# A change to a kernel

A Trainium2 kernel in Tile. Each change is traced through the code before it is run; then its result is given, and at the end why.

## The inputs

From the reference program:

~~~python
D_MODEL = 1024
BATCH = 1
SEQ = 256
DEPTH = 2
DEC_BATCH = 1
DEC_SEQ = 1024
PAST_LEN = 128
N_MIXERS = 2
N_GLA = (DEPTH + 1) // 2
N_SG = DEPTH // 2
GLA_HEADS = 4
GLA_DK = D_MODEL // 2
GLA_DV = D_MODEL
GLA_HK = GLA_DK // GLA_HEADS
GLA_HV = GLA_DV // GLA_HEADS
GLA_RANK = 16
GLA_TAU = 16.0
GLA_CHUNK = 64
SG_CHUNK = 128
SG_GROUPS = 4
SG_WIDTH = D_MODEL
SG_GD = SG_WIDTH // SG_GROUPS
FFN_HIDDEN = -(-8 * D_MODEL // 768) * 256
EPS = 1e-6
kernel_name = 'hybrid_gla_sgu_adaln_encoder'
_first_inputs = setup_inputs
_narrow_inputs = setup_inputs
~~~

The reference program's inputs, by name, type and shape:

~~~text
x_prompt: float32 [1, 256, 1024]
x_sample: float32 [1, 1024, 1024]
c_prompt: float32 [1, 1024]
c_sample: float32 [1, 1024]
norm_g: float32 [2, 4, 1024]
w_ada: float32 [2, 1024, 6144]
b_ada: float32 [2, 6144]
gla_w_in: float32 [1, 1024, 3072]
gla_w_gk1: float32 [1, 2, 1024, 16]
gla_w_gk2: float32 [1, 2, 16, 512]
gla_b_gk: float32 [1, 2, 512]
gla_g_head: float32 [1, 256]
gla_w_out: float32 [1, 1024, 1024]
sg_w_in: float32 [1, 1024, 2048]
sg_b_in: float32 [1, 2048]
sg_ln_g: float32 [1, 1024]
sg_ln_b: float32 [1, 1024]
sg_w_s: float32 [1, 4, 128, 128]
sg_b_s: float32 [1, 4, 128]
sg_w_out: float32 [1, 1024, 1024]
ffn_w_in: float32 [2, 1024, 5632]
ffn_w_out: float32 [2, 2816, 1024]
~~~

## The kernel

This version passes the check below. Parts that the changes do not touch are left out, as marked.

~~~python
from contextlib import ExitStack
import concourse.bass as bass
import concourse.tile as tile
from concourse import mybir
from concourse._compat import with_exitstack
from concourse.masks import make_identity
F32 = mybir.dt.float32
F32R = mybir.dt.float32r
U32 = mybir.dt.uint32
AF = mybir.ActivationFunctionType
ALU = mybir.AluOpType
PSUM = bass.MemoryType.PSUM
DRAM = bass.MemoryType.DRAM
D = 1024
KD = 8
NP = 256
NS = 1024
HID = 2816
NH = HID // 128
HEADS = 4
EPS = 1e-6
GELU_A = 0.7978845608028654
GELU_B = 0.044715 * GELU_A
BLK = {"A": 512, "B": 512, "C": 256}
COND = {"A": 0, "B": 0, "C": 1}
ORDER = ["C", "A", "B"]
DRING = 5
# ... lines 28 to 35 left out
):
    nc = tc.nc
    pe, act, dve, pool, dma = nc.tensor, nc.scalar, nc.vector, nc.gpsimd, nc.sync.dma_start
    const = ctx.enter_context(tc.tile_pool(name="const", bufs=1))
    hp = ctx.enter_context(tc.tile_pool(name="hp", bufs=1))
    rawp = ctx.enter_context(tc.tile_pool(name="rawp", bufs=3))
    up = ctx.enter_context(tc.tile_pool(name="up", bufs=DRING))
    psp = ctx.enter_context(tc.tile_pool(name="psp", bufs=1, space=PSUM))
    drp = ctx.enter_context(tc.tile_pool(name="drp", bufs=1, space=DRAM))
    uid = [0]
    def nm(s):
        uid[0] += 1
        return f"{s}_{uid[0]}"
    def ps_mm(wide=True):
        ps_mm.i += 1
        if wide and ps_mm.i % 5 >= 2:
            return ps_so()
        return psp.tile([128, 512], F32, tag="mm", bufs=2, name=nm("pmm"))
    ps_mm.i = 0
    def ps_ax():
        return psp.tile([128, 512], F32, tag="ax", bufs=3, name=nm("pax"))
    def ps_so():
        return psp.tile([128, 512], F32, tag="so", bufs=3, name=nm("pso"))
    ident = const.tile([128, 128], F32)
    make_identity(nc, ident)
    ones_d = const.tile([128, 128], F32)
    pool.memset(ones_d, 1.0 / D)
    eps_t = const.tile([128, 1], F32)
    pool.memset(eps_t, EPS)
    vec1 = const.tile([128, 98], F32)
    vec2 = const.tile([128, 96], F32)
    mods = [const.tile([128, 6, 2, 8], F32, name=nm("mods")) for _ in range(2)]
    sct = const.tile([128, 2, 8], F32)
    V_NG, V_GK, V_SGB, V_GH, V_C = 0, 64, 72, 80, 82
    hhi = {b: hp.tile([128, KD, n], F32R, name=nm("hhi" + b)) for b, n in BLK.items()}
    hlo = {b: hp.tile([128, KD, n], F32R, name=nm("hlo" + b)) for b, n in BLK.items()}
    x_dr = [{b: drp.tile([128, KD, n], F32, name=nm("xdr" + b)) for b, n in BLK.items()} for _ in range(4)]
    r_dr = [{b: drp.tile([128, 2, n], F32, name=nm("rdr" + b)) for b, n in BLK.items()} for _ in range(2)]
    og_dr = [{b: drp.tile([128, KD, n], F32, name=nm("ogdr" + b)) for b, n in BLK.items()} for _ in range(2)]
    class Units:
        def __init__(self):
            self.specs = []
            self.ready = []
            self.pos = 0
            self.extra = None
        def load(self):
            key, src, shape, extra = self.specs[self.pos]
            self.pos += 1
            raw = rawp.tile([128, 1024], F32, tag="raw", name=nm("raw"))
# ... lines 85 to 88 left out
            if extra:
                hi = self.extra.tile([128, 1024], F32R, tag="xhi", name=nm("xhi"))
                lo = self.extra.tile([128, 1024], F32R, tag="xlo", name=nm("xlo"))
            else:
                hi = up.tile([128, 1024], F32R, tag="uhi", name=nm("uhi"))
                lo = up.tile([128, 1024], F32R, tag="ulo", name=nm("ulo"))
            act.copy(hi, raw)
            dve.tensor_sub(lo, raw, hi.bitcast(F32))
            self.ready.append((key, hi, lo))
        def ahead(self, n):
            while len(self.ready) < n and self.pos < len(self.specs):
                self.load()
        def next(self, key, ahead=2):
            self.ahead(1)
            k, hi, lo = self.ready.pop(0)
            assert k == key, (k, key)
            self.ahead(ahead)
            return hi, lo
    units = Units()
    class Work:
        def __init__(self):
            self.q = []
            self.credit = 0.0
        def push(self, gen):
            self.q.append(gen)
            return gen
        def tick(self, us):
            self.credit += us
            while self.q and self.credit > 0:
                try:
                    self.credit -= next(self.q[0])
                except StopIteration:
                    self.q.pop(0)
            if not self.q:
                self.credit = 0.0
        def drain(self, gen=None):
            while self.q and (gen is None or gen in self.q):
                g = self.q.pop(0)
                for _ in g:
                    pass
                if g is gen:
                    break
            self.credit = 0.0
    vec = Work()
    fill = Work()
    def drain_with(gen, other):
        while gen in vec.q:
            vec.tick(1.0)
            if other is not None:
                next(other, None)
    def tick(us, rate=0.7):
        vec.tick(us * rate)
        fill.tick(us)
    def cols(w, m, width=128, k0=0, kn=KD):
        v = w.rearrange("(k p) m -> p k m", p=128)
        return v[:, k0 : k0 + kn, m : m + width]
    def spec_cols(key, w, c0):
        units.specs.append((key, cols(w, c0), 128, False))
    def spec_half(key, w, c0, i):
        units.specs.append((key, cols(w, c0, 256, 4 * i, 4), 256, False))
# ... lines 149 to 156 left out
    def spec_out(tag, w):
        for p in range(2):
            for m in range(8):
                spec_cols((tag, p, m), w, m * 128)
    def spec_ffn(L):
        for j in range(0, NH, 2):
            for jj in (j, j + 1):
                spec_cols(("a", L, jj), ffn_w_in[L], jj * 128)
                spec_cols(("b", L, jj), ffn_w_in[L], HID + jj * 128)
            for jj in (j, j + 1):
                units.specs.append((("o", L, jj), ffn_w_out[L][jj * 128 : (jj + 1) * 128, :], None, jj == j + 1))
# ... lines 168 to 177 left out
    def mm3(ps, w, blk):
        hi, lo = w
        seq = []
        for k in range(KD):
            c = slice(k * 128, (k + 1) * 128)
            seq += [
                (hi[:, c], hhi[blk][:, k, :]),
                (hi[:, c], hlo[blk][:, k, :]),
                (lo[:, c], hhi[blk][:, k, :]),
            ]
        for i, (l, r) in enumerate(seq):
            pe.matmul(ps, lhsT=l, rhs=r, start=(i == 0), stop=(i == len(seq) - 1))
# ... lines 190 to 202 left out
    def ada_group(L, g, wp, tag, nb, ahead=0):
        ps = ps_ax()
        pieces = [(k, hf) for k in range(KD) for hf in range(2)]
        raws = []
        def load(i):
            k, hf = pieces[i]
            raw = wp.tile([128, 1024], F32, tag=tag, bufs=nb, name=nm("wada"))
            c0 = g * 2048 + hf * 1024
            dma(out=raw, in_=w_ada[L, k * 128 : (k + 1) * 128, c0 : c0 + 1024])
            raws.append(raw)
        for i, (k, hf) in enumerate(pieces):
            while len(raws) <= min(i + ahead, len(pieces) - 1):
                load(len(raws))
            yield 2.6
            raw = raws[i]
            for q in range(2):
                p0 = 32 * (2 * hf + q)
                pe.matmul(
                    ps[p0 : p0 + 2, :], lhsT=sct[:, :, k], rhs=raw[:, q * 512 : (q + 1) * 512],
                    start=(k == 0), stop=(k == KD - 1), tile_position=(0, p0),
                )
        yield 2.6
        ada_rows = wp.tile([128, 1024], F32, tag=tag, bufs=nb, name=nm("adar"))
        pool.memset(ada_rows[:, 0:512], 0.0)
        for q in range(4):
            (act.copy if q % 2 else dve.tensor_copy)(ada_rows[32 * q : 32 * q + 2, 0:512], ps[32 * q : 32 * q + 2, :])
        pt = ps_ax()
        for j in range(4):
            pe.transpose(pt[:, j * 128 : (j + 1) * 128], ada_rows[:, j * 128 : (j + 1) * 128], ident)
        v = pt.rearrange("p (j q r) -> p q j r", j=4, q=4)
        md = mods[L]
        for vv in range(2):
            vec = 2 * g + vv
            bb = vec2[:, L * 48 + vec * 8 : L * 48 + vec * 8 + 8]
            for cd in range(2):
                dst = md[:, vec, cd, :]
                dve.tensor_tensor(
                    dst.rearrange("p (q j) -> p q j", q=2),
                    v[:, 2 * vv : 2 * vv + 2, :, cd],
                    bb.rearrange("p (q j) -> p q j", q=2), op=ALU.add,
                )
                ng = {1: 0, 2: 1, 4: 2, 5: 3}.get(vec)
                if ng is not None:
                    nv = vec1[:, V_NG + L * 32 + ng * 8 : V_NG + L * 32 + ng * 8 + 8]
                    if vec in (1, 4):
                        dve.scalar_tensor_tensor(out=dst, in0=dst, scalar=1.0, in1=nv, op0=ALU.add, op1=ALU.mult)
                    else:
                        dve.tensor_mul(dst, dst, nv)
    def sq_add(acc, a, k, p):
        n = a.shape[-1]
        if k == 0:
            act.activation(acc, a, AF.Square)
        else:
            sq = p.tile([128, n], F32, tag="sq", name=nm("sq"))
            act.activation(sq, a, AF.Square)
            dve.tensor_add(acc, acc, sq)
    def rstd_of(acc, n, p, ones=ones_d, exp=False):
        ms = ps_ax()[:, :n]
        pe.matmul(ms, lhsT=ones, rhs=acc, start=True, stop=True)
        return newton(ms, n, p, exp)
    def newton(ms, n, p, exp=False):
        r = p.tile([128, n], F32, tag="r", name=nm("r"))
        t = p.tile([128, n], F32, tag="t", name=nm("t"))
# ... lines 266 to 273 left out
        dve.tensor_mul(r, r, t)
        return r
    def col(md, v, cd, k):
        return md[:, v, cd, k : k + 1]
    def apply_norm(blk, L, first, xt, r, keep=None):
        n, cd, f = BLK[blk], COND[blk], BLK[blk] / 512
        md = mods[L]
        vsh, vsc = (0, 1) if first else (3, 4)
        last = None
        for k in range(KD):
            sh = col(md, vsh, cd, k)
            u = xt[:, k, :] if keep is None else keep.tile([128, n], F32, tag="u", name=nm("u"))
            dve.scalar_tensor_tensor(out=u, in0=xt[:, k, :], scalar=col(md, vsc, cd, k), in1=r, op0=ALU.mult, op1=ALU.mult)
            act.activation(hhi[blk][:, k, :], u, AF.Identity, bias=sh)
            yield 0.66 * f
            if last is not None:
                lo_part(blk, *last)
                yield 0.66 * f
            last = (k, u, sh)
        lo_part(blk, *last)
        yield 0.66 * f
    def lo_part(blk, k, u, sh):
        dve.scalar_tensor_tensor(
            out=hlo[blk][:, k, :], in0=u, scalar=sh, in1=hhi[blk][:, k, :].bitcast(F32), op0=ALU.add, op1=ALU.subtract,
        )
    def post_norm(blk, L, first, y, acc, xs, xd, p, acc2=None):
        n, cd, f = BLK[blk], COND[blk], BLK[blk] / 512
        md = mods[L]
        vg = 2 if first else 5
        kn = 512 // n
        pre = [load_piece(p, xs, blk, k) for k in (0, 1)]
        yield 2.0
        r = rstd_of(acc, n, p)
        yield 2.3 * f
        for k in range(KD):
            if k % kn == 0:
                xk = pre.pop(0)
                if k // kn + 2 < KD // kn:
                    pre.append(load_piece(p, xs, blk, k // kn + 2))
            dve.tensor_mul(y[:, k, :], y[:, k, :], r)
            yield 0.6 * f
            dve.scalar_tensor_tensor(
                out=y[:, k, :], in0=y[:, k, :], scalar=col(md, vg, cd, k), in1=xk[:, k % kn, :], op0=ALU.mult, op1=ALU.add
            )
            if xd is not None:
                dma(out=xd[blk][:, k, :], in_=y[:, k, :])
            yield 0.66 * f
            if acc2 is not None:
                sq_add(acc2, y[:, k, :], k, p)
                yield 0.6 * f
    def load_piece(p, src, blk, i):
        n = BLK[blk]
        kn = 512 // n
        t = p.tile([128, kn, n], F32, tag="xk", bufs=3, name=nm("xk"))
        dma(out=t, in_=src[blk][:, i * kn : (i + 1) * kn, :])
        return t
    def split_h(blk, k, a):
        act.copy(hhi[blk][:, k, :], a)
        dve.tensor_sub(hlo[blk][:, k, :], a, hhi[blk][:, k, :].bitcast(F32))
    gl1 = tc.tile_pool(name="gl1", bufs=1, reuse_waits="tile")
    g1p = gl1.__enter__()
    qs = {b: g1p.tile([128, n], F32, tag="q" + b, name=nm("q")) for b, n in BLK.items()}
    ks = {b: g1p.tile([128, n], F32, tag="k" + b, name=nm("k")) for b, n in BLK.items()}
    rr = {b: g1p.tile([128, n], F32R, tag="rr" + b, name=nm("rr")) for b, n in BLK.items()}
    with tc.tile_pool(name="st", bufs=1, reuse_waits="tile") as st:
        rows1 = st.tile([98, 128], F32)
        rows2 = st.tile([96, 128], F32)
        ngr = norm_g.rearrange("l s (k p) -> (l s k) p", p=128)
        dma(out=rows1[V_C : V_C + 8, :], in_=c_sample.rearrange("a (k p) -> (a k) p", p=128))
        dma(out=rows1[V_C + 8 : V_C + 16, :], in_=c_prompt.rearrange("a (k p) -> (a k) p", p=128))
        dma(out=rows1[V_NG : V_NG + 64, :], in_=ngr)
        dma(out=rows1[V_GK : V_GK + 8, :], in_=gla_b_gk[0].rearrange("e (h p) -> (e h) p", p=128))
        dma(out=rows1[V_SGB : V_SGB + 8, :], in_=sg_b_in[0, 0:1024].rearrange("(k p) -> k p", p=128))
        dma(out=rows1[V_GH : V_GH + 2, :], in_=gla_g_head[0].rearrange("(k p) -> k p", p=128))
        dma(out=rows2, in_=b_ada.rearrange("l (k p) -> (l k) p", p=128))
        pt = ps_ax()
        pe.transpose(pt[:, 0:98], rows1, ident[:98, :98])
        dve.tensor_copy(vec1, pt[:, 0:98])
        pt = ps_ax()
        pe.transpose(pt[:, 0:96], rows2, ident[:96, :96])
        dve.tensor_copy(vec2, pt[:, 0:96])
        act.activation(sct, vec1[:, V_C : V_C + 16].rearrange("p (c k) -> p c k", c=2), AF.Silu)
        xt = {}
        src = {"A": (x_sample[0], 0), "B": (x_sample[0], 512), "C": (x_prompt[0], 0)}
        def store_x(blk):
            for k in range(0, KD, 4):
                dma(out=x_dr[0][blk][:, k : k + 4, :], in_=xt[blk][:, k : k + 4, :])
        def load_x(blk, tiles=None):
            n = BLK[blk]
            if blk not in xt:
                xt[blk] = st.tile([128, KD, n], F32, tag="xt" + blk, name=nm("xt"))
            t = xt[blk]
            s, o = src[blk]
            for i in tiles or range(n // 128):
                a = rawp.tile([128, D], F32, tag="raw", name=nm("xtok"))
                dma(out=a, in_=s[o + i * 128 : o + (i + 1) * 128, :])
                for hf in range(2):
                    ps = ps_mm()
                    for j in range(4):
                        k = 4 * hf + j
                        pe.transpose(ps[:, j * 128 : (j + 1) * 128], a[:, k * 128 : (k + 1) * 128], ident)
                    (act.copy if hf or blk == "B" else dve.tensor_copy)(
                        t[:, 4 * hf : 4 * hf + 4, i * 128 : (i + 1) * 128], ps.rearrange("p (j t) -> p j t", j=4)
                    )
        class STP:
            def tile(self, shape, dt, tag, name):
                return st.tile(shape, dt, tag=tag, bufs=3 if tag == "r" else 2, name=name)
        stp = STP()
        accs = {}
        def norm_b():
            n = BLK["B"]
            acc = st.tile([128, n], F32, tag="accB", bufs=1, name=nm("acc"))
            for k in range(KD):
                sq_add(acc, xt["B"][:, k, :], k, stp)
                yield 0.6
            yield 0.6
            r = rstd_of(acc, n, stp)
            yield 2.3
            yield from apply_norm("B", 0, True, xt["B"], r, stp)
        def squares(blk):
            accs[blk] = st.tile([128, BLK[blk]], F32, tag="acc" + blk, bufs=1, name=nm("acc"))
            for k in range(KD):
                sq_add(accs[blk], xt[blk][:, k, :], k, stp)
        class ADP:
            i = 0
            def tile(self, shape, dt, tag, bufs, name):
                self.i += 1
                return up.tile(shape, dt, tag=("uhi", "ulo")[self.i % 2], name=name)
        rs = {}
        ada = ada_group(0, 0, ADP(), "wada", None)
        def ada_n(n):
            for _ in range(n):
                next(ada, None)
        g1hi = up.tile([128, 1024], F32R, tag="uhi", name=nm("g1hi"))
        raw = rawp.tile([128, 1024], F32, tag="raw", name=nm("raw"))
# ... lines 409 to 428 left out
        def gk1(blk):
# ... lines 430 to 435 left out
            tmp = stp.tile([128, n], F32, tag="sq", name=nm("g1t"))
# ... lines 437 to 442 left out
        def qk(blk, wq, wk, rate=0.7):
            n = BLK[blk]
            us_ = 5.2 * n / 512
            ps = ps_mm(False)[:, :n]
            mm3(ps, wq, blk)
            act.activation(qs[blk], ps, AF.Copy, scale=128.0 ** -0.5)
            tick(us_, rate)
            ps = ps_mm(False)[:, :n]
            mm3(ps, wk, blk)
            last_copy[0] = act.copy(ks[blk], ps)
            tick(us_, rate)
        wq, wk = units.next(("q", 0), 1), units.next(("k", 0), 0)
        for _ in apply_norm("C", 0, True, xt["C"], rs["C"], stp):
            pass
        gens = {"A": apply_norm("A", 0, True, xt["A"], rs["A"], stp), "B": norm_b()}
        for blk in ORDER:
# ... lines 459 to 470 left out
    with tc.tile_pool(name="gl", bufs=1, reuse_waits="tile") as gl:
        NTQ = 6
        w2hi = gl.tile([128, 512], F32R)
        w2lo = gl.tile([128, 512], F32R)
        ones_h = gl.tile([128, 128], F32)
        pool.memset(ones_h, 1.0 / 256)
        causal = gl.tile([128, 128], F32)
        pool.memset(causal, 1.0)
        pool.affine_select(out=causal, in_=causal, pattern=[[1, 128]], compare_op=ALU.is_ge, fill=0.0, base=0, channel_multiplier=-1)
        rmask = gl.tile([128, 512], F32)
        pool.memset(rmask, 1.0)
        pool.memset(rmask.rearrange("p (c j) -> p c j", j=64)[:, :, 0:1], 0.0)
        ngk = gl.tile([128, 8], F32)
        dve.tensor_scalar(ngk, vec1[:, V_GK : V_GK + 8], -1.0, None, ALU.mult)
        raw = rawp.tile([128, 1024], F32, tag="raw", name=nm("raw"))
# ... lines 486 to 491 left out
        def tq(n):
            return gl.tile([128, n], F32, tag="tq", bufs=NTQ, name=nm("tq"))
        vs = {}
        def vproj(blk, wv):
            nt = BLK[blk] // 128
            v = gl.tile([128, nt, 256], F32, tag="v" + blk, name=nm("v"))
            for i in range(0, nt, 2):
                ps = ps_mm(False)
                for s in range(2):
                    mm3_tok(ps[:, s * 256 : (s + 1) * 256], wv, blk, (i + s) * 128)
                dve.tensor_copy(v[:, i : i + 2, :].rearrange("p a b -> p (a b)"), ps)
                tick(5.2, 1.0)
            vs[blk] = v
        def prep(h, e, blk, out):
            n = BLK[blk]
            f = n / 512
            nt, nch = n // 128, n // 64
            z = ps_ax()[:, :n]
            c = slice(h * 128, (h + 1) * 128)
            b0 = 64 * e
            pe.matmul(z, lhsT=w2hi[b0 : b0 + 64, c], rhs=rr[blk][b0 : b0 + 64, :], start=True, stop=False)
            pe.matmul(z, lhsT=w2lo[b0 : b0 + 32, c], rhs=rr[blk][b0 : b0 + 32, :], start=False, stop=True)
            bg = vec1[:, V_GK + e * 4 + h : V_GK + e * 4 + h + 1]
            nbg = ngk[:, e * 4 + h : e * 4 + h + 1]
            t1, t2 = tq(n), tq(n)
            act.activation(t1, z, AF.Abs, bias=bg)
            act.activation(t2, z, AF.Relu, bias=nbg, scale=-1.0)
            act.activation(t1, t1, AF.Exp, scale=-1.0)
            act.activation(t1, t1, AF.Ln, bias=1.0)
            yield 1.5 * f
            dve.tensor_add(t2, t2, t1)
            rm = rmask[:, :n]
            v2 = t2.rearrange("p (c j) -> p c j", j=64)
            v1 = t1.rearrange("p (c j) -> p c j", j=64)
            if e == 0:
                dve.tensor_tensor_scan(t1, rm, t2, 0.0, ALU.mult, ALU.add)
                last = v1[:, :, 63:64]
            else:
                dve.tensor_tensor_scan(t1[:, ::-1], rm, t2[:, ::-1], 0.0, ALU.mult, ALU.add)
                last = v1[:, :, 0:1]
            dve.tensor_sub(v2, v1, last.to_broadcast([128, nch, 64]))
            dec = gl.tile([128, nch], F32, tag="dec", bufs=2, name=nm("dec"))
            act.activation(dec.unsqueeze(2), last, AF.Exp, scale=-1.0 / 16)
            dec2 = dec.rearrange("p (t c) -> p t c", c=2)
            dect = gl.tile([128, nt, 1], F32, tag="dect", bufs=3, name=nm("dect"))
            e1 = tq(n)
            act.activation(e1, t1, AF.Exp, scale=-1.0 / 16)
            act.activation(t1, t1, AF.Exp, scale=1.0 / 16)
            act.activation(t2, t2, AF.Exp, scale=1.0 / 16)
            yield 1.8 * f
            qx = gl.tile([128, nt, 192], F32, tag="qx", bufs=2, name=nm("qx"))
            kd = gl.tile([128, nt, 128], F32, tag="kd", bufs=2, name=nm("kd"))
            kx = gl.tile([128, nt, 3, 64], F32, tag="kx", bufs=2, name=nm("kx"))
            t3 = lambda a: a.rearrange("p (t c) -> p t c", c=128)
            t4 = lambda a: a.rearrange("p (t c j) -> p t c j", c=2, j=64)
            dve.tensor_mul(dect, dec2[:, :, 0:1], dec2[:, :, 1:2])
            q0 = 0 if e == 0 else 64
            dve.tensor_mul(qx[:, :, q0 : q0 + 128], t3(qs[blk]), t3(e1))
            dve.tensor_mul(kd, t3(ks[blk]), t3(t1))
            yield 1.2 * f
            dve.tensor_mul(kx[:, :, 0:3:2, :], t4(ks[blk]), t4(t2))
            i0, i1 = (0, 1) if e == 0 else (2, 0)
            dve.tensor_mul(kx[:, :, 1, :], kx[:, :, i0, :], dec2[:, :, i1 : i1 + 1].to_broadcast([128, nt, 64]))
            j0, j1 = (128, 0) if e == 0 else (0, 1)
            dve.tensor_mul(qx[:, :, j0 : j0 + 64], qx[:, :, 64:128], dec2[:, :, j1 : j1 + 1].to_broadcast([128, nt, 64]))
            out.append((qx, kd, kx, dect))
            yield 1.3 * f
        pbuf = {b: gl.tile([128, n], F32, tag="p" + b, name=nm("p")) for b, n in BLK.items()}
        state = {0: None, 1: None}
        os_ = {}
        def inter(qx, i):
            return qx[:, i, :].rearrange("p (c j) -> p c j", j=64)[:, 0:3:2, :]
        def step(h, e, blk, pr):
# ... lines 565 to 573 left out
            if e == 1:
                o = os_[blk] = gl.tile([128, 2, n], F32, tag="o" + blk, name=nm("o"))
# ... lines 576 to 579 left out
            kt = gl.tile([128, n], F32, tag="kt", bufs=2, name=nm("kt"))
# ... lines 581 to 600 left out
            for j, i in enumerate(tiles):
                S = state[e]
# ... lines 603 to 605 left out
                if not last:
                    pn = ps_so()[:, :256]
                    pe.matmul(pn, lhsT=kt[:, c0 : c0 + 128], rhs=vs[blk][:, i, :], start=True, stop=True)
                    Sn = gl.tile([128, 256], F32, tag=f"S{e}", bufs=2, name=nm("S"))
# ... lines 610 to 633 left out
        class TQP:
            def tile(self, shape, dt, tag, name):
                return tq(shape[1])
        tqp = TQP()
        r_done = set()
        def rproj(h, pairs):
            ws = {}
            for d, blk in pairs:
                if d not in ws:
                    ws[d] = units.next(("r", h, d))
                n = BLK[blk]
                ps = ps_mm(False)[:, :n]
                hi, lo = ws[d]
                for k in range(KD):
                    c = slice(k * 128, (k + 1) * 128)
                    pe.matmul(ps, lhsT=hi[:, c], rhs=hhi[blk][:, k, :], start=(k == 0), stop=False)
                    pe.matmul(ps, lhsT=hi[:, c], rhs=hlo[blk][:, k, :], start=False, stop=False)
                    pe.matmul(ps, lhsT=lo[:, c], rhs=hhi[blk][:, k, :], start=False, stop=(k == KD - 1))
                    yield 0.65 * n / 512
                t = tq(n)
                dve.tensor_copy(t, ps)
                dma(out=r_dr[h % 2][blk][:, d, :], in_=t)
                if d == 1:
                    r_done.add((h, blk))
        def head_norm(blk):
            n = BLK[blk]
            f = n / 512
            o = os_[blk]
            acc = tq(n)
            for d in range(2):
                sq_add(acc, o[:, d, :], d, tqp)
            r = rstd_of(acc, n, tqp, ones=ones_h, exp=True)
            yield 3.0 * f
            for d in range(2):
                dve.tensor_mul(o[:, d, :], o[:, d, :], r)
                yield 0.6 * f
        last_silu = [None]
        def log_exp_set(after):
            with tc.issue_after(after.ins):
                act.preload_act_table_set("natural_log_exp_and_others")
        def head_gate(h, blk):
            n = BLK[blk]
            f = n / 512
            o = os_[blk]
            gs = []
            for d in range(2):
                g = tq(n)
                dma(out=g, in_=r_dr[h % 2][blk][:, d, :])
                gs.append(g)
            yield 0.1
            for d, g in enumerate(gs):
                last_silu[0] = act.activation(g, g, AF.Silu)
                dve.scalar_tensor_tensor(
                    out=o[:, d, :], in0=o[:, d, :], scalar=vec1[:, V_GH + d : V_GH + d + 1], in1=g, op0=ALU.mult, op1=ALU.mult,
                )
                if h < 3:
                    dma(out=og_dr[0][blk][:, 2 * h + d, :], in_=o[:, d, :])
                else:
                    split_h(blk, 6 + d, o[:, d, :])
                    if d == 1 and blk != "B":
                        log_exp_set(last_silu[0])
                yield 0.9 * f
        def old_heads(blk):
            n = BLK[blk]
            kn = 512 // n
            def ld(i):
                a = tq(512).rearrange("p (k n) -> p k n", k=kn)
                dma(out=a, in_=og_dr[0][blk][:, i * kn : (i + 1) * kn, :])
                return a
            pre = [ld(0)]
            yield 0.3
            for i in range(6 // kn):
                if i + 1 < 6 // kn:
                    pre.append(ld(i + 1))
                a = pre.pop(0)
                for j in range(kn):
                    split_h(blk, i * kn + j, a[:, j, :])
                    yield 0.6 * n / 512
        STEPS = [(1, "C"), (1, "B"), (1, "A"), (0, "C"), (0, "A"), (0, "B")]
        RATES = (
            {1: {"C": 2.2, "B": 1.0, "A": 1.0}, 0: {"C": 2.2, "A": 0.9, "B": 0.9}},
            {1: {"C": 1.9, "B": 1.2, "A": 1.2}, 0: {"C": 1.5, "A": 0.6, "B": 0.6}},
        )
        for h in range(HEADS):
            if h > 0:
                wq, wk = units.next(("q", h), 1), units.next(("k", h))
                for blk in ORDER:
                    qk(blk, wq, wk)
                vec.drain()
            preps = []
            log_exp_set((last_copy if h == 0 else last_silu)[0])
            vec.push(prep(h, *STEPS[0], preps))
            vec.push(prep(h, *STEPS[1], preps))
            vec.tick(0.1)
            wv = [units.next(("v", h, i), 2 - i) for i in range(2)]
            if h in (1, 2):
                fill.push(ada_group(0, h, rawp, "raw", 3))
            for blk in ORDER:
                vproj(blk, wv)
            vec.drain()
            fill.drain()
            pairs = [(d, b) for b in ORDER for d in range(2)] if h == 3 else [(d, b) for d in range(2) for b in ORDER]
            fill.push(rproj(h, pairs))
            for i, (e, blk) in enumerate(STEPS):
                nxt_prep = prep(h, *STEPS[i + 1], preps) if 0 < i < len(STEPS) - 1 else iter(())
                next(nxt_prep, None)
                ny = BLK[blk] // 128
                rate = RATES[h == 3][e][blk]
                for y, us_ in enumerate(step(h, e, blk, preps.pop(0))):
                    fill.tick(rate * (2.0 if y == 0 else 0.75 if ny == 4 else 0.5) if ny == 4 else rate * (1.2 if y == 0 else 0.9))
                    if y > 0:
                        next(nxt_prep, None)
                    if ny == 2 and y == 2:
                        next(nxt_prep, None)
                    if e == 0:
                        vec.tick(1.8 if h < 3 or blk != "A" else 1.0)
                for _ in nxt_prep:
                    pass
                if h == 3:
                    if e == 0:
                        vec.push(head_norm(blk))
                        vec.push(head_gate(h, blk))
                    if i >= 2 and i != 4:
                        ob = {2: "C", 3: "A", 5: "B"}[i]
                        while (3, ob) not in r_done:
                            fill.tick(1.0)
                        vec.push(old_heads(ob))
                elif e == 0:
                    vec.push(head_norm(blk))
            fill.drain()
            if h == 3:
                units.ahead(4)
                break
            for blk in ORDER:
                vec.push(head_gate(h, blk))
        vec.drain()
    gl1.__exit__(None, None, None)
    yp = ctx.enter_context(tc.tile_pool(name="yp", bufs=1, reuse_waits="tile"))
    bt = ctx.enter_context(tc.tile_pool(name="bt", bufs=2, reuse_waits="tile"))
    def ytile(blk):
        return yp.tile([128, KD, BLK[blk]], F32, tag="y" + blk, name=nm("y"))
    def acc_tile(blk):
        return bt.tile([128, BLK[blk]], F32, tag="acc" + blk, bufs=1, name=nm("acc"))
    def out_proj(tag, L, xs, xd):
        gens = {}
        for p, blks in enumerate((["C", "A"], ["B"])):
            ys = {b: ytile(b) for b in blks}
            acc = {b: acc_tile(b) for b in blks}
            if p == 0:
                order = [(m, "C") for m in range(4)] + [(m, "A") for m in range(4)]
                order += [(m, b) for m in range(4, 8) for b in blks]
            else:
                order = [(m, "B") for m in range(8)]
            w = {}
            for m, b in order:
                if m not in w:
                    w[m] = units.next((tag, p, m), 1 if p == 0 and m < 4 else 2)
                ps = ps_mm()[:, : BLK[b]]
                mm3(ps, w[m], b)
                act.copy(ys[b][:, m, :], ps)
                sq_add(acc[b], ys[b][:, m, :], m, bt)
                tick(5.2 * BLK[b] / 512, 0.9)
            if p == 0:
                vec.drain()
                units.ahead(2)
            for b in blks:
                gens[b] = boundary(b, L, True, ys[b], acc[b], xs, xd)
                if p == 0:
                    vec.push(gens[b])
        return gens
    def boundary(blk, L, first, y, acc, xs, xd):
        if xd is None:
            yield from post_norm(blk, L, first, y, acc, xs, xd, bt)
            return
        acc2 = acc_tile(blk)
        yield from post_norm(blk, L, first, y, acc, xs, xd, bt, acc2)
        yield 1.5
        r = rstd_of(acc2, BLK[blk], bt)
        yield 2.3 * BLK[blk] / 512
        yield from apply_norm(blk, L if first else L + 1, not first, y, r)
    def ffn(L, gens_in, fp, done):
        units.extra = fp
        ys, acc = {}, {}
        for j in range(0, NH, 2):
# ... lines 818 to 820 left out
            for ib, blk in enumerate(order):
                n = BLK[blk]
                us_ = 5.2 * n / 512
                if j == 0:
                    ada = None
                    if L == 0 and blk == "B":
                        ada = ada_group(1, 0, rawp, "raw", 3, 2)
                    drain_with(gens_in[blk], ada)
                    if ada is not None:
                        fill.push(ada)
                    if blk == "A":
                        vec.push(gens_in["B"])
                    ys[blk] = ytile(blk)
                if last:
                    acc[blk] = acc_tile(blk)
                gs = []
                for jj in range(2):
                    if ib == 0:
                        ua.append(units.next(("a", L, j + jj), 2 if jj == 0 else 1))
                        ub.append(units.next(("b", L, j + jj), 2 if jj == 0 else 1))
                    pa = ps_mm()[:, :n]
                    mm3(pa, ua[jj], blk)
                    s = bt.tile([128, n], F32, tag="sq", name=nm("s"))
                    act.activation(s, pa, AF.Silu)
                    tick(us_, 0.95 if j == 0 else 0.7)
                    pb = ps_mm()[:, :n]
                    mm3(pb, ub[jj], blk)
                    dve.tensor_mul(s, s, pb)
                    g = fp.tile([128, 2, n], F32R, tag=f"g{n}", bufs=3 if n == 512 else 2, name=nm("g"))
                    act.copy(g[:, 0, :], s)
                    dve.tensor_sub(g[:, 1, :], s, g[:, 0, :].bitcast(F32))
                    gs.append(g)
                    tick(us_, 0.95 if j == 0 else 0.7)
                if ib == 0:
                    uo.append(units.next(("o", L, j), 1))
                    uo.append(units.next(("o", L, j + 1), 0))
                pss = {}
                def part(m, jj):
                    c = slice(m * 128, (m + 1) * 128)
                    if jj == 0:
                        pss[m] = ps_mm()[:, :n]
                    ps = pss[m]
                    hi, lo = uo[jj]
                    g = gs[jj]
                    pe.matmul(ps, lhsT=hi[:, c], rhs=g[:, 0, :], start=(jj == 0), stop=False)
                    pe.matmul(ps, lhsT=hi[:, c], rhs=g[:, 1, :], start=False, stop=False)
                    pe.matmul(ps, lhsT=lo[:, c], rhs=g[:, 0, :], start=False, stop=(jj == 1))
                NF = 4
                for m in range(NF):
                    part(m, 0)
                for m in range(8):
# ... lines 872 to 875 left out
                    if j == 0:
                        act.copy(yk, pss[m])
                    else:
                        dve.tensor_add(yk, yk, pss[m])
                    if last:
                        sq_add(acc[blk], yk, m, bt)
                    tick(us_ / 4, 0.95 if j == 0 else 0.7)
                if last:
                    done(blk, ys[blk], acc[blk])
            if j == 2 and L == 0:
                fill.drain()
            units.ahead(4 if not last else 3)
    gens = out_proj("go", 0, x_dr[0], x_dr[1])
    units.ahead(3)
    nxt = {}
    def ffn0_done(blk, y, acc):
        nxt[blk] = boundary(blk, 0, False, y, acc, x_dr[1], x_dr[2])
        if blk != "B":
            vec.push(nxt[blk])
    with tc.tile_pool(name="f0", bufs=1, reuse_waits="tile") as fp:
        ffn(0, gens, fp, ffn0_done)
    with tc.tile_pool(name="sg", bufs=1, reuse_waits="tile") as sg:
        def bc_row(src_row, n):
            t = sg.tile([128, n], F32, tag="bc", bufs=2, name=nm("bc"))
            dma(out=t, in_=src_row.partition_broadcast(128))
            return t
        bv = bc_row(sg_b_in[0, 1024:2048], 1024)
        lng = bc_row(sg_ln_g[0], 1024)
        bsb = sg.tile([128, 4, 128], F32)
        dma(out=bsb.rearrange("p g t -> p (g t)"), in_=sg_b_s[0].rearrange("g t -> (g t)").partition_broadcast(128))
        wst = sg.tile([128, 4, 128], F32)
        eps4 = sg.tile([128, 1], F32)
        pool.memset(eps4, 4.0 * EPS)
        def gelu2(x, out):
            w = x.shape[-1]
            t = bt.tile([128, w], F32, tag="sq", name=nm("ge"))
            act.activation(t, x, AF.Square, scale=GELU_B**0.5)
            dve.scalar_tensor_tensor(out=t, in0=t, scalar=GELU_A, in1=x, op0=ALU.add, op1=ALU.mult)
            act.activation(t, t, AF.Tanh)
            dve.scalar_tensor_tensor(out=out, in0=t, scalar=1.0, in1=x, op0=ALU.add, op1=ALU.mult)
        vv = {}
        def sv_proj(g, blk, wv, rate=0.55):
            nt = BLK[blk] // 128
            if blk not in vv:
                vv[blk] = ytile(blk).rearrange("p k n -> p (k n)").rearrange("p (t d) -> p t d", d=1024)
            v = vv[blk]
            for i in range(0, nt, 2):
                ps = ps_mm()
                for s in range(2):
                    mm3_tok(ps[:, s * 256 : (s + 1) * 256], wv, blk, (i + s) * 128)
                dve.tensor_add(
                    v[:, i : i + 2, g * 256 : (g + 1) * 256], ps.rearrange("p (t d) -> p t d", t=2),
                    bv[:, g * 256 : (g + 1) * 256].unsqueeze(1).to_broadcast([128, 2, 256]),
                )
                tick(5.2, rate)
        mvs, bns = {}, {}
        def gelu_v(blk, half):
            v = vv[blk]
            nt = BLK[blk] // 128
            if half == 0:
                bns[blk] = sg.tile([128, nt, 2, 6], F32, tag="bn" + blk, bufs=1, name=nm("bn"))
            for i in range(nt):
                a = v[:, i, half * 512 : (half + 1) * 512]
                gelu2(a, a)
                yield 1.3
                dve.bn_stats(bns[blk][:, i, half, :], a)
                yield 0.6
        def ln_stats(blk):
            nt = BLK[blk] // 128
            mv = sg.tile([128, nt, 2], F32, tag="mv" + blk, bufs=1, name=nm("mv"))
            for i in range(nt):
                dve.bn_aggr(mv[:, i, :], bns[blk][:, i, :, :])
            rs = sg.tile([128, nt, 1], F32, tag="rs" + blk, bufs=1, name=nm("rs"))
            tt = sg.tile([128, nt, 1], F32, tag="tt", bufs=2, name=nm("tt"))
# ... lines 950 to 957 left out
        def ln_apply(blk, half, lnb):
            v = vv[blk]
            mv, rs = mvs[blk]
            c = slice(half * 512, (half + 1) * 512)
            for i in range(BLK[blk] // 128):
                dve.scalar_tensor_tensor(out=v[:, i, c], in0=v[:, i, c], scalar=mv[:, i, 0:1], in1=lng[:, c], op0=ALU.subtract, op1=ALU.mult)
                dve.scalar_tensor_tensor(out=v[:, i, c], in0=v[:, i, c], scalar=rs[:, i, :], in1=lnb[:, c], op0=ALU.mult, op1=ALU.add)
                yield 1.3
        us = {}
        def u_pre(m, blk, w):
            n = BLK[blk]
            ps = ps_mm()[:, :n]
            mm3(ps, w, blk)
            u = sg.tile([128, n], F32, tag="u" + blk, bufs=2, name=nm("u"))
            act.activation(u, ps, AF.Identity, bias=vec1[:, V_SGB + m : V_SGB + m + 1])
            us[m, blk] = u
        def u_gelu(m):
            for blk in ORDER:
                gelu2(us[m, blk], us[m, blk])
                yield 1.3 * BLK[blk] / 512
        w_u0 = units.next(("su", 0), 2)
        w01 = [[units.next(("sv", g, i), 2 - i if g == 0 else 1 - i) for i in range(2)] for g in range(2)]
        for blk in ORDER:
            ada = ada_group(1, 1, rawp, "raw", 3, 2) if blk == "B" else None
            drain_with(nxt[blk], ada)
            if ada is not None:
                fill.push(ada)
                fill.push(ada_group(1, 2, rawp, "raw", 3))
            if blk == "A":
                vec.push(nxt["B"])
            u_pre(0, blk, w_u0)
            tick(5.2 * BLK[blk] / 512, 0.8)
            for g in range(2):
                sv_proj(g, blk, w01[g], 0.8)
        raw = rawp.tile([128, 1024], F32, tag="raw", name=nm("raw"))
        dma(out=raw[:, 0:512].rearrange("p (g s) -> p g s", g=4), in_=sg_w_s[0].rearrange("g t s -> t g s"))
        pw = ps_ax()
        for g in range(4):
            pe.transpose(pw[:, g * 128 : (g + 1) * 128], raw[:, g * 128 : (g + 1) * 128], ident)
        dve.tensor_copy(wst.rearrange("p g t -> p (g t)"), pw)
        for blk in ORDER:
            vec.push(gelu_v(blk, 0))
        vec.push(u_gelu(0))
        w23 = [[units.next(("sv", g, i), 2 - i if g == 2 else 1 - i) for i in range(2)] for g in (2, 3)]
        for ib, blk in enumerate(ORDER):
            for g in (2, 3):
                sv_proj(g, blk, w23[g - 2], 0.8)
            vec.push(gelu_v(blk, 1))
            vec.push(ln_stats(blk))
            if ib == 0:
                pass
        lnb = bc_row(sg_ln_b[0], 1024)
        for half in range(2):
            for blk in ORDER:
                vec.push(ln_apply(blk, half, lnb))
        def u_proj(m, blk, w):
            u_pre(m, blk, w)
            u = us[m, blk]
            gelu2(u, u)
            tick(5.2 * BLK[blk] / 512, 0.7)
        def spatial(m, blk, spill=True):
            n = BLK[blk]
            nt = n // 128
            g = m // 2
            ps = ps_ax()[:, :n]
            for i in range(nt):
                pe.matmul(ps[:, i * 128 : (i + 1) * 128], lhsT=vv[blk][:, i, m * 128 : (m + 1) * 128], rhs=wst[:, g, :], start=True, stop=True)
            t = bt.tile([128, n], F32, tag="t", name=nm("sp"))
            dve.tensor_add(
# ... lines 1027 to 1031 left out
            if spill:
                dma(out=og_dr[1][blk][:, m, :], in_=u)
        def reload(blk):
            n = BLK[blk]
            kn = 512 // n
            pre = [load_piece(bt, og_dr[1], blk, 0)]
            yield 0.3
            for i in range(6 // kn):
                if i + 1 < 6 // kn:
                    pre.append(load_piece(bt, og_dr[1], blk, i + 1))
                a = pre.pop(0)
                for j in range(kn):
                    split_h(blk, i * kn + j, a[:, j, :])
                    yield 0.6 * n / 512
        def tail(blk):
            for m in (6, 7):
                spatial(m, blk, spill=False)
                split_h(blk, m, us[m, blk])
                yield 2.0 * BLK[blk] / 512
        for m in range(1, 6):
            w = units.next(("su", m))
            if m == 1:
                for blk in ORDER:
                    u_pre(1, blk, w)
                    tick(5.2 * BLK[blk] / 512, 1.0)
                while len(vec.q) > 3:
                    vec.drain(vec.q[0])
                vec.q.insert(0, u_gelu(1))
            else:
                for blk in ORDER:
                    u_proj(m, blk, w)
            if m == 2:
                vec.drain(vec.q[0]) if len(vec.q) > 3 else None
            if m == 5:
                vec.drain()
            for blk in ORDER:
                spatial(m - 1, blk)
        for blk in ORDER:
            spatial(5, blk)
        w67 = [units.next(("su", m)) for m in (6, 7)]
        for blk in ORDER:
            for m in (6, 7):
                u_proj(m, blk, w67[m - 6])
            vec.push(reload(blk))
            vec.push(tail(blk))
        vec.drain()
        fill.drain()
    gens = out_proj("so", 1, x_dr[2], x_dr[3])
    units.ahead(3)
    with tc.tile_pool(name="f1", bufs=1, reuse_waits="tile") as fp:
        dst = {"A": (y_sample[0], 0), "B": (y_sample[0], 512), "C": (y_prompt[0], 0)}
        def emit(blk, y, i, ot, hf):
            d, o = dst[blk]
            ps = ps_mm()
            for j in range(4):
                pe.transpose(ps[:, j * 128 : (j + 1) * 128], y[:, hf * 4 + j, i * 128 : (i + 1) * 128], ident)
            (act.copy if hf else dve.tensor_copy)(ot[:, hf * 512 : (hf + 1) * 512], ps)
        def rows_out(blk, y):
            d, o = dst[blk]
            for i in range(BLK[blk] // 128):
                ot = rawp.tile([128, D], F32, tag="raw", name=nm("ot"))
                for hf in range(2):
                    emit(blk, y, i, ot, hf)
                    yield 0.4
                dma(out=d[o + i * 128 : o + (i + 1) * 128, :], in_=ot)
        def finish_c(y, acc):
            g = post_norm("C", 1, False, y, acc, x_dr[3], None, bt)
            d, o = dst["C"]
            ots = [rawp.tile([128, D], F32, tag="raw", name=nm("ot")) for _ in range(2)]
            for hf in range(2):
                for _ in range(10 if hf == 0 else 20):
                    yield next(g, 0.0)
                for i, ot in enumerate(ots):
                    emit("C", y, i, ot, hf)
                    dma(out=d[o + i * 128 : o + (i + 1) * 128, hf * 512 : (hf + 1) * 512], in_=ot[:, hf * 512 : (hf + 1) * 512])
        fin = {}
        def ffn1_done(blk, y, acc):
            fin[blk] = y
            if blk == "C":
                vec.push(rows_out("B", fin["B"]))
                vec.push(finish_c(y, acc))
                return
            vec.push(post_norm(blk, 1, False, y, acc, x_dr[3], None, bt))
            if blk == "B":
                vec.push(rows_out("A", fin["A"]))
        ffn(1, gens, fp, ffn1_done)
        vec.drain()
_INS = [
    "x_prompt", "x_sample", "c_prompt", "c_sample", "norm_g", "w_ada", "b_ada",
    "gla_w_in", "gla_w_gk1", "gla_w_gk2", "gla_b_gk", "gla_g_head", "gla_w_out",
    "sg_w_in", "sg_b_in", "sg_ln_g", "sg_ln_b", "sg_w_s", "sg_b_s", "sg_w_out",
    "ffn_w_in", "ffn_w_out",
]
_OUTS = [((1, 256, 1024), "float32"), ((1, 1024, 1024), "float32")]
def kernel(**inputs):
    import numpy as _np
    import concourse.bacc as _bacc
    import concourse.tile as _tile
    from concourse import mybir as _mybir
    from concourse.bass_utils import run_bass_kernel_spmd as _run
    nc = _bacc.Bacc("TRN2", target_bir_lowering=False, num_devices=1, dynamic_dma_scratch_size=1024)
    arrays, args = {}, []
    for name in _INS:
        a = _np.ascontiguousarray(inputs[name])
        arrays[f"in_{name}_dram"] = a
        args.append(nc.dram_tensor(f"in_{name}_dram", a.shape, _mybir.dt.from_np(a.dtype), kind="ExternalInput").ap())
    for i, (shape, dtype) in enumerate(_OUTS):
        dt = _mybir.dt.from_np(_np.dtype(dtype))
        args.append(nc.dram_tensor(f"out_{i}_dram", shape, dt, kind="ExternalOutput").ap())
    with _tile.TileContext(nc) as tc:
        encoder_kernel(tc, *args)
    r = _run(nc, [arrays], core_ids=[0])
    return tuple(r.results[0][f"out_{i}_dram"] for i in range(len(_OUTS)))
~~~

## The check

Each version is built for the chip and then run in the instruction-level simulator with its race detector on. The run must end, and the outputs must be finite and agree with the reference within bounds. A version can fail by a data race, a semaphore race, a deadlock, NaN or inf, wrong values, a read of memory that it has not written, or a refusal by the build. The simulator fills memory that was never written with NaN and refuses most reads of bytes that still belong to an earlier tile. Tile gives a tile its slot at its first write; tiles of one tag take their slots in the order in which the code first writes them, while other ready work may be reordered; a deadlock over slots is found when the kernel is built. The race detector takes semaphore waits and drains, with what follows from them, as order. Queue order serves between TensorE's matmuls and transposes, except in the row-tile case below; on another engine it does not order a compute instruction's write after an earlier compute instruction's read, whatever the distance. It also counts as data races, when nothing orders them, two engines on one PSUM bank and 32-partition quadrant, reads included; two matmuls from different row tiles of one tiling mode into one bank and quadrant; and two Pool instructions in which different Q7 cores both read or both write the same 16 partitions, the cores being counted from each operand's start partition. A wait on an engine's compute instruction covers its earlier compute instructions. Most reads of SBUF or PSUM bytes last written under another tensor's name are refused, padding included.

## Change 1, to the kernel above

~~~diff
--- before.py
+++ after.py
@@ -296,20 +296,23 @@
         dve.scalar_tensor_tensor(
             out=hlo[blk][:, k, :], in0=u, scalar=sh, in1=hhi[blk][:, k, :].bitcast(F32), op0=ALU.add, op1=ALU.subtract,
         )
-    def post_norm(blk, L, first, y, acc, xs, xd, p, acc2=None):
+    def post_norm(blk, L, first, y, acc, xs, xd, p, acc2=None, pre=None):
         n, cd, f = BLK[blk], COND[blk], BLK[blk] / 512
         md = mods[L]
         vg = 2 if first else 5
         kn = 512 // n
-        pre = [load_piece(p, xs, blk, k) for k in (0, 1)]
+        if pre is None:
+            pre = [load_piece(p, xs, blk, k) for k in (0, 1)]
+        loaded = len(pre)
         yield 2.0
         r = rstd_of(acc, n, p)
         yield 2.3 * f
         for k in range(KD):
             if k % kn == 0:
                 xk = pre.pop(0)
-                if k // kn + 2 < KD // kn:
-                    pre.append(load_piece(p, xs, blk, k // kn + 2))
+                if loaded < KD // kn:
+                    pre.append(load_piece(p, xs, blk, loaded))
+                    loaded += 1
             dve.tensor_mul(y[:, k, :], y[:, k, :], r)
             yield 0.6 * f
             dve.scalar_tensor_tensor(
@@ -726,7 +729,7 @@
             vec.push(prep(h, *STEPS[1], preps))
             vec.tick(0.1)
             wv = [units.next(("v", h, i), 2 - i) for i in range(2)]
-            if h in (1, 2):
+            if h == 1:
                 fill.push(ada_group(0, h, rawp, "raw", 3))
             for blk in ORDER:
                 vproj(blk, wv)
@@ -766,7 +769,7 @@
                 break
             for blk in ORDER:
                 vec.push(head_gate(h, blk))
-        vec.drain()
+        drain_with(vec.q[-1], ada_group(0, 2, rawp, "raw", 3, 2))
     gl1.__exit__(None, None, None)
     yp = ctx.enter_context(tc.tile_pool(name="yp", bufs=1, reuse_waits="tile"))
     bt = ctx.enter_context(tc.tile_pool(name="bt", bufs=2, reuse_waits="tile"))
@@ -792,7 +795,7 @@
                 mm3(ps, w[m], b)
                 act.copy(ys[b][:, m, :], ps)
                 sq_add(acc[b], ys[b][:, m, :], m, bt)
-                tick(5.2 * BLK[b] / 512, 0.9)
+                tick(5.2 * BLK[b] / 512, 0.72 if p else 0.9)
             if p == 0:
                 vec.drain()
                 units.ahead(2)
@@ -975,6 +978,12 @@
             for blk in ORDER:
                 gelu2(us[m, blk], us[m, blk])
                 yield 1.3 * BLK[blk] / 512
+        raw = rawp.tile([128, 1024], F32, tag="raw", name=nm("raw"))
+        dma(out=raw[:, 0:512].rearrange("p (g s) -> p g s", g=4), in_=sg_w_s[0].rearrange("g t s -> t g s"))
+        pw = ps_ax()
+        for g in range(4):
+            pe.transpose(pw[:, g * 128 : (g + 1) * 128], raw[:, g * 128 : (g + 1) * 128], ident)
+        dve.tensor_copy(wst.rearrange("p g t -> p (g t)"), pw)
         w_u0 = units.next(("su", 0), 2)
         w01 = [[units.next(("sv", g, i), 2 - i if g == 0 else 1 - i) for i in range(2)] for g in range(2)]
         for blk in ORDER:
@@ -988,13 +997,9 @@
             u_pre(0, blk, w_u0)
             tick(5.2 * BLK[blk] / 512, 0.8)
             for g in range(2):
+                if blk == "B":
+                    units.ahead(1 + 2 * g)
                 sv_proj(g, blk, w01[g], 0.8)
-        raw = rawp.tile([128, 1024], F32, tag="raw", name=nm("raw"))
-        dma(out=raw[:, 0:512].rearrange("p (g s) -> p g s", g=4), in_=sg_w_s[0].rearrange("g t s -> t g s"))
-        pw = ps_ax()
-        for g in range(4):
-            pe.transpose(pw[:, g * 128 : (g + 1) * 128], raw[:, g * 128 : (g + 1) * 128], ident)
-        dve.tensor_copy(wst.rearrange("p g t -> p (g t)"), pw)
         for blk in ORDER:
             vec.push(gelu_v(blk, 0))
         vec.push(u_gelu(0))
@@ -1081,23 +1086,29 @@
     with tc.tile_pool(name="f1", bufs=1, reuse_waits="tile") as fp:
         dst = {"A": (y_sample[0], 0), "B": (y_sample[0], 512), "C": (y_prompt[0], 0)}
         def emit(blk, y, i, ot, hf):
-            d, o = dst[blk]
             ps = ps_mm()
             for j in range(4):
                 pe.transpose(ps[:, j * 128 : (j + 1) * 128], y[:, hf * 4 + j, i * 128 : (i + 1) * 128], ident)
-            (act.copy if hf else dve.tensor_copy)(ot[:, hf * 512 : (hf + 1) * 512], ps)
+            act.copy(ot[:, hf * 512 : (hf + 1) * 512], ps)
         def rows_out(blk, y):
             d, o = dst[blk]
             for i in range(BLK[blk] // 128):
                 ot = rawp.tile([128, D], F32, tag="raw", name=nm("ot"))
                 for hf in range(2):
                     emit(blk, y, i, ot, hf)
-                    yield 0.4
+                    yield 0.7
                 dma(out=d[o + i * 128 : o + (i + 1) * 128, :], in_=ot)
-        def finish_c(y, acc):
-            g = post_norm("C", 1, False, y, acc, x_dr[3], None, bt)
+        def load_xc():
+            ts = []
+            for i in range(2):
+                t = fp.tile([128, 4, 256], F32, tag="g512", bufs=3, name=nm("xc"))
+                dma(out=t, in_=x_dr[3]["C"][:, 4 * i : 4 * i + 4, :])
+                ts += [t[:, 0:2, :], t[:, 2:4, :]]
+            return ts
+        def finish_c(y, acc, xc):
+            g = post_norm("C", 1, False, y, acc, x_dr[3], None, bt, pre=xc)
             d, o = dst["C"]
-            ots = [rawp.tile([128, D], F32, tag="raw", name=nm("ot")) for _ in range(2)]
+            ots = [fp.tile([128, D], F32, tag="g512", bufs=3, name=nm("ot")) for _ in range(2)]
             for hf in range(2):
                 for _ in range(10 if hf == 0 else 20):
                     yield next(g, 0.0)
@@ -1108,13 +1119,16 @@
         def ffn1_done(blk, y, acc):
             fin[blk] = y
             if blk == "C":
+                vec.push(finish_c(y, acc, fin["xc"]))
                 vec.push(rows_out("B", fin["B"]))
-                vec.push(finish_c(y, acc))
                 return
+            if blk == "B":
+                fin["xc"] = load_xc()
             vec.push(post_norm(blk, 1, False, y, acc, x_dr[3], None, bt))
             if blk == "B":
-                vec.push(rows_out("A", fin["A"]))
+                fill.push(rows_out("A", fin["A"]))
         ffn(1, gens, fp, ffn1_done)
+        fill.drain()
         vec.drain()
 _INS = [
     "x_prompt", "x_sample", "c_prompt", "c_sample", "norm_g", "w_ada", "b_ada",
~~~

### Trace

1. Hunks in order.
- `post_norm` gains `pre=None` and a counter `loaded`; touches tag "xk" in `bt`.
- The head loop pushes `ada_group(0, h, ...)` only for h == 1.
- The `vec.drain()` after the heads becomes `drain_with(vec.q[-1], ada_group(0, 2, rawp, "raw", 3, 2))`; touches tags "raw" and "ax", and `mods[0]` vectors 4 and 5.
- `out_proj` ticks at 0.72 in pass 1.
- The `wst` build (raw, `pw`, transposes, copy) moves ahead of the first units of the sg phase.
- `units.ahead(1 + 2 * g)` is added for block B; tags uhi/ulo, five slots.
- `emit` copies on ScalarE only; `rows_out` yields 0.7; `load_xc` and `ots` take tag "g512" of `fp`; `finish_c` gets `xc`.
- `ffn1_done` reorders its pushes, puts `rows_out("A")` in `fill`, and a `fill.drain()` is added.

2. `post_norm` with `pre=None`. For n = 512, kn = 1: `loaded` starts at 2; at k = 0 it loads piece 2, at k = 1 piece 3, at k = 5 piece 7, and then `loaded < 8` is false. The old test `k // kn + 2 < KD // kn` gave the same pieces. For n = 256, kn = 2, pieces 2 and 3 load at k = 0 and k = 2. Behaviour is unchanged.

3. Who now writes `mods[0]` vectors 4 and 5? `ada_group` writes `vec = 2 * g + vv`, so group 2 writes exactly 4 and 5, in its tail after the last `yield 2.6`. Before, `fill.push` followed by `fill.drain()` ran it to the end. Now the generator is created only as an argument of `drain_with` and is held nowhere else.

4. How many `next` calls does that generator need? `pieces` has 8 × 2 = 16 entries. The first call loads pieces 0 to 2 and stops at `yield 2.6` for piece 0. Call 2 issues the matmuls of piece 0 and stops for piece 1. Call 17 issues piece 15's matmuls and stops at the second `yield 2.6`. Call 18 runs the copies, the transposes and the writes to `md`. So 18 calls are needed.

5. How many does `drain_with` give? Its loop is `while gen in vec.q: vec.tick(1.0)` followed by `next(other, None)`: one call per unit of credit, ending when `vec.q[-1]` leaves the queue. Nothing after the loop finishes `other`; in `ffn` and in the sg phase the same call is followed by `fill.push(ada)`, but here no push follows. The count therefore depends on the cost left in `vec`.

6. Cost left at the `break` for h = 3. Costs: head_norm at n = 512 is 3.0 + 2 × 0.6 = 4.2; head_gate is 0.1 + 1.8 = 1.9; old_heads is 0.3 + 6 × 0.6 = 3.9. For C they are 2.1, 1.0 and 2.1.
- After step i = 2: old_heads C, 2.1, is queued. Step i = 3 (C, e = 0) ticks 1.8 per yield.
- After i = 3: 2.1 + 1.0 + 3.9 = 7.0 is added.
- Step i = 4 (A) ticks 1.0 per yield; then 6.1 is added.
- Step i = 5 (B) ticks 1.8 per yield; then 4.2 + 1.9 + 3.9 = 10.0 is added, old_heads B being last.

7. The number of yields in `step` is in partly left-out lines. The driver bears on it: `if ny == 2 and y == 2` expects three yields for two tiles, that is ny + 1. A second check: with five yields for ny = 4, the fill budget of h = 3 is 5.7 + 6 + 6 + 4.5 + 3 + 3 = 28.2, against rproj's 26 in all. Five yields fit. Then step A consumes about 5.0 and step B up to 9.0, out of 7.0 + 6.1 = 13.1. What is left at the end is about 10.0, that is about 10 or 11 iterations. With four yields instead, 4.0 + 7.2 = 11.2 is consumed and about 11.9 is left, still about 12. Credit debt is bounded by one yield and is already counted in these costs. Reaching 18 would need no more than about 6.1 of credit spent over steps A and B, about two yields per step, which the driver excludes.

8. Consequence: the generator stops around piece 9 to 11, with its PSUM group open and its tail never run. `mods[0][:, 4]` and `[:, 5]` get no write: `ada_group(0, 0)` writes 0 and 1, `ada_group(0, 1)` writes 2 and 3, and the printed code has no other writer for layer 0. The few loaded raw tiles left unread simply release after their last access, which blocks nothing visible.

9. First reader: out_proj's boundary for C calls `post_norm` (vector 2, written) and then `apply_norm(blk, 0, False, ...)`, with `vsh, vsc = (3, 4)`. `scalar=col(md, vsc, cd, k)` reads vector 4 in `scalar_tensor_tensor`. `mods[0]` is its own tile in the `const` pool, with bufs=1 and a unique name, so its bytes belong to no earlier tile; they hold the NaN fill. `u` becomes NaN, then `hhi`/`hlo`, then the FFN and both outputs. No refusal over an earlier tile's bytes applies here.

10. The `wst` move: `wst` is allocated just before, `raw` is loaded by the DMA before the transposes, and `pw` is copied once by VectorE. It closes there.

11. `units.ahead` for B: at g = 0, w_u0's last reader `u_pre(0, "B", ...)` is already written, so one load takes its slot beside the four of `w01`. At g = 1, `w01[0]`'s readers are all written, so three ready units and two of `w01[1]` make five. No cycle.

12. The g512 tiles: [128,4,256], [128,1024] and [128,2,512] are each 4 KiB per partition. First writes come in the order xc0, xc1, ots0, ots1. Ten `next` calls reach k = 3 (two leading yields plus eight), so xc0's readers all precede ots1's first write and its slot can be freed. C uses g256, so no g512 follows from `ffn`.

13. Could `rows_out("A")` in `fill` be written before post_norm A ends? `fin["A"]` used under B and `fin["B"]` under C put A before B before C. B's ticks give 31.2 × 0.7 = 21.8, against post_norm A's 4.3 + 10.1 = 14.4. It is finished before the push.

14. Weighing: the truncated `ada_group(0, 2)` is certain on any schedule, since it is settled while the program is written. The remaining hunks close. The forecast is that layer 0's second norm scale is never written and NaN appears at the first `apply_norm` of the FFN input. A report phrased as a read of never-written memory is the nearest alternative; since such memory is filled with NaN and belongs to no earlier tile, NaN on the way is the likelier first failure.

Verdict before the run: it produces NaN or inf (chance of passing: 6 in 100).

### Result

The version read memory that it had not written, or went out of bounds.

~~~text
RuntimeError: Attempt to read data for sbuf tensor mods_1_83 (id: 11) accessed memory that's uninitialized
~~~

## Trying a fix

Trace steps 3 to 9 found this fault: `mods_1_83` is likely `mods[0]`, the first name from `nm("mods")`, read without a write. The simulator refuses the read before NaN can spread. The generator handed to `drain_with` must be run to its end before `out_proj`.

~~~diff
--- before.py
+++ after.py
@@ -770,5 +770,8 @@
             for blk in ORDER:
                 vec.push(head_gate(h, blk))
-        drain_with(vec.q[-1], ada_group(0, 2, rawp, "raw", 3, 2))
+        ada = ada_group(0, 2, rawp, "raw", 3, 2)
+        drain_with(vec.q[-1], ada)
+        fill.push(ada)
+        fill.drain()
     gl1.__exit__(None, None, None)
     yp = ctx.enter_context(tc.tile_pool(name="yp", bufs=1, reuse_waits="tile"))
~~~

`fill` is empty after the last head, so `fill.drain()` runs only the rest of group 2 and its tail writes vectors 4 and 5 before `out_proj` is traced. The pieces left need three raw slots, each freed by a matmul already written, so no slot cycle is expected. The remaining risk is a race or wrong values in the later hunks that the first failure hid; the build itself already accepted their slots. Chance of passing: 88 in 100.

The patched version passed the check.

The run confirms that the full group 2 suffices; it was not run on a chip, and no run tested the other hunks alone. The patch cures the fault and keeps the change. The cause's "must be run to its end before `out_proj`" is too strict: C's `apply_norm`, pushed after pass 0, reads first. No second printed place shows the slip.

## Why change 1 failed

The deciding rule, a read of bytes that nothing wrote, comes from the message and the code. Before the change, `fill.push` and the `fill.drain()` after `vproj` ran the group to its end, whatever vector work remained. A chip would be harmed: it would scale by whatever bytes SBUF held (not run).

The trace in hindsight. The trace's cause was right; the kind of failure was not. Steps 3 to 8 decided it.

False words stand in step 9, "`u` becomes NaN, then `hhi`/`hlo`", and step 14, "NaN on the way is the likelier first failure": the simulator refused the read itself, so no NaN came first.

The recount holds: 16 pieces and 18 calls; 7.0, 6.1 and 10.0 of queued cost; 28.2 against 26. Step 7's yield count of `step` rested on left-out lines; the result fits a tail that did not run, and does not confirm the exact count. Steps 10 to 13 found no second fault, and the patched version, which keeps those hunks, passed.

To carry over. When a generator is handed to a helper that advances it only while other work lasts, count the calls that it needs against the calls it gets, and check that something finishes it before the first read of what its tail writes.
